# A change to a kernel

A Trainium2 kernel in raw Bass for eight cores. Each change is traced through the code before it is run; then its result is given, and at the end why.

## The inputs

From the reference program:

~~~python
D_MODEL = 2048
BATCH = 1
SEQ = 256
DEPTH = 1
NSA_HEADS = 16
NSA_KV_HEADS = 4
NSA_Q_PER_KV = NSA_HEADS // NSA_KV_HEADS
NSA_HEAD_DIM = 128
CMP_BLOCK = 32
CMP_STRIDE = 16
SLC_BLOCK = 64
SLC_TOP = 16
WINDOW = 512
Q_BLOCK = 128
ROPE_THETA = 500000.0
ROPE_DIM = NSA_HEAD_DIM // 4
SSM_D_INNER = D_MODEL
SSM_HEAD_DIM = 64
SSM_HEADS = SSM_D_INNER // SSM_HEAD_DIM
SSM_GROUPS = 4
SSM_HEADS_PER_GROUP = SSM_HEADS // SSM_GROUPS
SSM_STATE = 128
SSM_CONV = 4
SSM_CHUNK = 128
SSM_CONV_CH = SSM_D_INNER + 2 * SSM_GROUPS * SSM_STATE
PEER_HEADS = 8
PEER_N_KEYS = 128
PEER_N_EXPERTS = PEER_N_KEYS * PEER_N_KEYS
PEER_D_KEY = 256
PEER_TOPK = 16
TOKEN_BLOCK = 128
Q_COLS = NSA_HEADS * NSA_HEAD_DIM
KV_COLS = 3 * 2 * NSA_KV_HEADS * NSA_HEAD_DIM
NSA_GATE_COLS = 3 * NSA_HEADS
Z_COLS = SSM_D_INNER
XBC_COLS = SSM_CONV_CH
DT_COLS = SSM_HEADS
MERGE_COLS = 2 * D_MODEL
IN_SIZES = (Q_COLS, KV_COLS, NSA_GATE_COLS, Z_COLS, XBC_COLS, DT_COLS, MERGE_COLS)
EPS = 1e-6
~~~

The reference program's inputs, by name, type and shape, before any split over the cores:

~~~text
x: float32 [1, 256, 2048]
attn_norm: float32 [1, 2048]
w_in: float32 [1, 2048, 14416]
gate_bias: float32 [1, 2, 2048]
nsa_cmp_pos: float32 [1, 2, 32, 128]
nsa_cmp_w1: float32 [1, 2, 4096, 128]
nsa_cmp_b1: float32 [1, 2, 128]
nsa_cmp_w2: float32 [1, 2, 128, 128]
ssm_conv_w: float32 [1, 4, 3072]
ssm_conv_b: float32 [1, 3072]
ssm_dt_bias: float32 [1, 32]
ssm_a_log: float32 [1, 32]
ssm_d: float32 [1, 32]
ssm_norm: float32 [1, 2048]
w_branch_nsa: float32 [1, 2048, 2048]
w_branch_ssm: float32 [1, 2048, 2048]
w_out: float32 [1, 2048, 2048]
ffn_norm: float32 [1, 2048]
peer_w_q: float32 [1, 2048, 2048]
peer_sub_keys: float32 [1, 8, 2, 128, 128]
peer_u: float32 [1, 16384, 2048]
peer_v: float32 [1, 16384, 2048]
final_norm: float32 [2048]
~~~

## The kernel

This version passes the check below. Parts that the changes do not touch are left out, as marked.

~~~python
from contextlib import ExitStack
import numpy as np
import concourse.bass as bass
from concourse import mybir
from concourse.alu_op_type import AluOpType as ALU
ACT = mybir.ActivationFunctionType
AX = mybir.AxisListType
F32 = mybir.dt.float32
# ... lines 9 to 14 stand in the diff
KT = D // P
S = 256
ST = S // P
OWN = S // CORES
OWN_AT = S - OWN
J = P // OWN
COLS = D // J
EPS = 1e-6
NEG = -1e30
FLOOR = -3.0e38
HEADS, GROUPS, HD = 16, 4, 128
# ... lines 26 to 28 left out
NC = S // CS - CB // CS + 1
GN = GROUPS * NC
ROPE = HD // 4
THETA = 500000.0
SH, SHG, SPD = 32, 8, 64
CONV = 4
X_T, B_T = 16, 4
PH, NKEY, TOPK = 8, 128, 16
PASSES = PH // J
EXPERTS = PASSES * TOPK
PIECE = 2048
# ... lines 40 to 45 stand in the diff
T_MASK, T_CB, T_C01, T_TRI, T_QCOS, T_QSIN = 0, S, S + NC, S + 2 * NC, S + 2 * NC + ST * OWN, \
    S + 2 * NC + ST * OWN + ROPE // 2
T_END = T_QSIN + ROPE // 2
V_AN, V_CW, V_CBI, V_B1, V_POS, V_DTB, V_AL, V_D, V_W2 = 0, 16, 112, 136, 138, 202, 234, 266, 298
V_END = V_W2 + 2 * P
O_SN, O_FFN, O_FIN = range(3)
def stream_order():
    of = lambda kind, n=KT: [(kind, i) for i in range(n)]
    def spread_over(heavy, light):
# ... lines 55 to 72 left out
BEFORE_IN_BANK = {"mg0": "q", "c": "z", "mg1": "c", "bn": "mg0", "bs": "mg1", "wo": "bn", "wqa": "bs", "wqb": "wo"}
READ_BY = {"q": ("q_raw", 1), "z": ("z_ready", 1), "mg0": ("gate_ready", 1), "c": ("c_kept", 1), "mg1": ("gate_ready", 2),
           "bn": ("bn_gated", 1), "bs": ("bs_gated", 1), "wo": ("x2_ready", 1)}
FIRST_OUT = {"cmpk": 0, "cmpv": 4, "slck": 8, "wink": 12, "v": 16, "b": 20, "x": 24}
K_AT = {"cmpk": 0, "slck": 4, "wink": 8, "cmpv": 12}
def core_tables(core):
# ... lines 79 to 88 left out
    for st in range(ST):
        at = r[:, None] + st * P
        table[:, T_TRI + st * OWN:T_TRI + (st + 1) * OWN] = (at >= pad) & (at <= OWN_AT + np.arange(OWN)[None, :])
# ... lines 92 to 94 left out
    key_table = np.concatenate([np.tile(np.cos(ang), (2, 1)), np.concatenate([-np.sin(ang), np.sin(ang)])], axis=1)
# ... lines 96 to 99 left out
class Steps:
    def __init__(self, eng, sem):
        self.eng, self.sem, self.n = eng, sem, 0
    def mark(self, ins):
        self.n += 1
        ins.then_inc(self.sem, 1)
    def wait(self):
        self.eng.wait_ge(self.sem, self.n)
    def __call__(self, ins):
        self.mark(ins)
        self.wait()
    def apart(self, ins):
        self(ins)
        self.eng.nop(nofuse=True)
def build(nc, a):
    with ExitStack() as ctx:
        def sb(name, n, dt=F32, stack=ctx):
            return stack.enter_context(nc.sbuf_tensor(name + "_sb", [P, n], dt))
        def sem(name):
            return ctx.enter_context(nc.semaphore(name))
# ... lines 120 to 129 stand in the diff
        mT = sb("mT", ST * SH * OWN)
        vtok = sb("vtok", ST * 2 * 512)
        bT = kT[:, 0:B_T * S]
        conv_buf = sb("conv_buf", 2 * S)
        xs_buf = sb("xs_buf", 2 * S)
        c_T = sb("c_T", GROUPS * OWN)
        q_row, z_row, g0_row, g1_row, sq_row = (sb(n, COLS) for n in ("q_row", "z_row", "g0_row", "g1_row", "sq_row"))
        c_pre = q_row[:, 0:S]
        qT = sb("qT", 512)
        oT = qT
        late_rows = late[:, 0:4 * COLS]
        x2_row, h2_row, fT = (late[:, n * COLS:(n + 1) * COLS] for n in (4, 5, 6))
        kc, vc = sb("kc", GN), sb("vc", GROUPS * HD)
        dtT = conv_buf[:, 0:S]
        hid_row, hid = xs_buf[:, 0:P], xs_buf[:, P:P + 2 * GN]
        const, table, par = sb("const", C_END), sb("table", T_END), sb("par", V_END)
        dt_s = sb("dt_s", 64 * 9)
# ... lines 147 to 153 stand in the diff
        bank = [ctx.enter_context(nc.psum_tensor(f"bank{i}", [P, 512], F32)) for i in range(8)]
        ident, ones, tri, same = (const[:, c:c + P] for c in (C_IDENT, C_ONES, C_TRI, C_SAME))
        iota16 = const[:, C_IOTA:C_IOTA + 16]
        own_eye = ident[:, P - OWN:P]
        own_tri = table[:, T_TRI:T_TRI + ST * OWN]
        def own_par(k):
            return late_rows[:, k * COLS:(k + 1) * COLS]
        def slot_ap(n, width=PIECE):
            at = (n % SLOTS) * PIECE
            return ring[:, at:at + width]
        bias_rows = {"mg0": g0_row[0:J, :], "mg1": g1_row[0:J, :]}
        norm_rows = late[0:J, 4 * COLS:7 * COLS]
        own_sums = tok[:, 0:SH * OWN]
        placed = [tok[:, 2048:2048 + CB * GN], vtok[:, 0:CB * GN]]
        probs = [tok[:, b * 512:(b + 1) * 512] for b in range(2)]
        probs_T = [tok[:, 1024 + b * 512:1024 + (b + 1) * 512] for b in range(2)]
        cmp_probs, cmp_probs_T = tok[:, 2048:2048 + GN], tok[:, 2112:2112 + GROUPS * P]
        def sq_sum(c):
            return mT[:, (4 + c) * S:(5 + c) * S]
        def rot_tmp(n):
            return tok[0:ROPE, (n % 2) * 512:(n % 2 + 1) * 512]
# ... lines 175 to 183 stand in the diff
        v_step, a_step = sem("v_step"), sem("a_step")
        x_in = [sem(f"x_in{c}") for c in range(4)]
        E = {}
        def ev(name):
            if name not in E:
                E[name] = sem(name)
            return E[name]
        block = ctx.enter_context(nc.Block())
        def out_of(kind, i):
            return FIRST_OUT[kind] + i
        def lo_ap(n):
            at = (n % SLOTS) * PIECE
            return ring_lo[:, at:at + PIECE]
        def hi_of(m):
            return w_hi[:, (m % 2) * PIECE:(m % 2 + 1) * PIECE]
        def wait_used(eng, kind, i):
            eng.wait_ge(piece_used, AT[kind, i] + 1)
        def wait_product(eng, kind):
# ... lines 202 to 211 stand in the diff
            return (n - N_STREAM) // SLOTS + 1
        @block.sync
        def _(sp):
            for c in range(4):
                sp.dma_start(tok[:, c * 1024:(c + 1) * 1024], a["x_T"][:, c * 1024:(c + 1) * 1024]).then_inc(x_in[c], 16)
            for n, (kind, i) in enumerate(STREAM):
                if n >= SLOTS:
                    sp.wait_ge(piece_used, n - SLOTS + 1)
                width = KT * SMALL if kind == "small" else PIECE
                sp.dma_start(slot_ap(n, width), a[kind][i]).then_inc(landed[n % SLOTS], 16)
# ... lines 222 to 225 left out
        def _(pe):
            def use_piece(n):
                pe.wait_ge(landed[n % SLOTS], 16 * (n // SLOTS + 1))
# ... lines 229 to 233 left out
            def feature_tile(n, kind, i):
# ... lines 235 to 238 left out
                for part, (w, x) in enumerate(((hi, h_hi), (hi, h_lo), (lo, h_hi))):
                    if m == 0 and part == 1:
                        pe.wait_ge(ev("h_lo"), 4)
                    if part == 2:
                        pe.wait_ge(lo_ready, m + 1)
                    for k in range(KT):
                        if m == 0 and part == 0 and k % 4 == 0:
                            pe.wait_ge(ev("h_hi"), k // 4 + 1)
                        mm = pe.matmul(bank[o % 2][:, 0:S], w[:, k * P:(k + 1) * P], x[:, k * S:(k + 1) * S],
                                       start=(part == 0 and k == 0), stop=(part == 2 and k == KT - 1))
                mm.then_inc(piece_used, 1)
            def value_piece(n, i):
# ... lines 251 to 253 left out
                for part, (w, x) in enumerate(((hi, h_hi), (hi, h_lo), (lo, h_hi))):
                    if part == 2:
                        pe.wait_ge(lo_ready, m + 1)
                    for st in range(ST):
                        if quarter == 0 and part == 0:
                            wait_bank_read(out_of("v", 2 * b) + st)
                        for k in range(4):
                            kt = quarter * 4 + k
                            mm = pe.matmul(bank[st][:, :], x[:, kt * S + st * P:kt * S + (st + 1) * P],
                                           w[:, k * 512:(k + 1) * 512], start=(quarter == 0 and part == 0 and k == 0),
                                           stop=(quarter == 3 and part == 2 and k == 3))
# ... lines 265 to 267 left out
            def wait_own_bank_read(kind):
                if kind in BEFORE_IN_BANK:
                    name, count = READ_BY[BEFORE_IN_BANK[kind]]
                    pe.wait_ge(ev(name), count)
            def own_piece(n, kind, i, lhs, per=1):
                b, w, cols = own_bank(kind), slot_ap(n), COLS // per
# ... lines 274 to 276 left out
                for k in range(per):
                    kt = i * per + k
                    for j in range(J):
                        at = k * J * cols + j * cols
                        mm = pe.matmul(b[j * OWN:(j + 1) * OWN, 0:cols], lhs(kt), w[:, at:at + cols],
                                       start=(kt == 0), stop=(kt == KT - 1 and kind not in bias_rows))
# ... lines 283 to 328 left out
            def w1_piece(n, m):
# ... lines 330 to 333 left out
                for l in range(8):
                    at = m * 8 + l
# ... lines 336 to 339 left out
            def turn_hidden():
                pe.wait_ge(ev("hid_kept"), 2)
                pe.transpose(bank[6][:, 0:P], hid_row[:, :], ident).then_inc(ev("hid_turned"), 1)
# ... lines 343 to 360 left out
            def scores(g):
# ... lines 362 to 364 left out
                for b in range(2):
                    at = (K_AT[("slck", "wink")[b]] + g) * S
# ... lines 367 to 381 left out
            def attend(g):
# ... lines 383 to 385 left out
                for b in range(2):
                    for st in range(ST):
                        at = (b * ST + st) * 512 + g * P
# ... lines 389 to 400 left out
            def decay_sums():
# ... lines 402 to 405 left out
                pe.matmul(bank[4][:, 96:128], tri, dta[:, SH:2 * SH], start=False, stop=True).then_inc(ev("acs_sum"), 1)
# ... lines 407 to 451 left out
            def join_rows(x, out, done):
                pe.matmul(out[:, 0:1], same, x, start=True, stop=True).then_inc(done, 1)
            def turn_own_x(c):
                pe.wait_ge(x_in[c], 16)
                for q in range(KT // J):
                    at = (c * (KT // J) + q) * S
# ... lines 458 to 538 left out
            for i in range(KT):
# ... lines 540 to 543 left out
            for i in range(KT):
# ... lines 545 to 551 left out
            for s, kind in enumerate(("wqa", "wqb")):
                for i in range(8):
                    own_piece(AT[kind, i], kind, i, from_rows(fT), per=2)
                    if (kind, i) == ("wqa", 3):
                        for j in range(J):
                            rows = slice(j * OWN, (j + 1) * OWN)
                            pe.matmul(bank[(0, 1, 6, 7)[j]][:, :], same[rows, :], h2_row[rows, :], start=True, stop=True)\
# ... lines 559 to 566 left out
                for c in range(2):
                    for j in range(J):
                        at = ((s * J + j) * 2 + c) * NKEY
                        mm = pe.matmul(bank[5][j * OWN:(j + 1) * OWN, c * NKEY:(c + 1) * NKEY],
                                       qT[:, c * P + j * OWN:c * P + (j + 1) * OWN], sub_keys[:, at:at + NKEY],
                                       start=True, stop=True)
                mm.then_inc(ev("key_scores"), 1)
            pe.wait_ge(ev("h_rep_kept"), J)
            for j in range(J):
# ... lines 576 to 582 stand in the diff
                by_block = slot_ap(n).rearrange("p (h q j c) -> p h j q c", h=2, q=2, j=J)
# ... lines 584 to 598 stand in the diff
                pe.wait_ge(ev("x3_sq"), h + 1)
                mm = pe.matmul(bank[6][:, 0:1], same, stat[:, 80 + h:81 + h], start=(h == 0), stop=(h == 1))
                if h == 1:
                    mm.then_inc(ev("x3_sum"), 1)
            pe.wait_ge(ev("picked"), EXPERTS)
            for q in range(QUARTERS):
                last_quarter(q)
            join_half(0)
            join_half(1)
        @block.gpsimd
        def _(pool):
            pool.memset(ones, 1.0).then_inc(ev("shapes_made"), 1)
            pool.wait_ge(ev("shapes_made"), 1)
            pool.affine_select(ident, ones, pattern=[[-1, P]], compare_op=ALU.is_equal, fill=0.0, base=0,
                               channel_multiplier=1).then_inc(ev("shapes_made"), 1)
            pool.affine_select(tri, ones, pattern=[[1, P]], compare_op=ALU.is_ge, fill=0.0, base=0,
# ... lines 615 to 621 left out
            for c in range(4):
                pool.wait_ge(ev("h_ready"), c + 1)
                pool.tensor_copy(h_end[:, c * 256:(c + 1) * 256].rearrange("p (k t) -> p k t", k=4),
                                 tok[:, c * 1024:(c + 1) * 1024].rearrange("p (k t) -> p k t", k=4)[:, :, S - 64:S])\
# ... lines 626 to 630 left out
            for m, (kind, e) in enumerate(gathers):
                n = N_STREAM + m
                if kind == "u" and e % TOPK == 0:
                    pool.wait_ge(ev("expert_ready"), e // TOPK + 1)
                if m < SLOTS:
                    pool.wait_ge(piece_used, n - SLOTS + 1)
                else:
                    last_kind, last = gathers[m - SLOTS]
                    pool.wait_ge(ev("u_used" if last_kind == "u" else "v_used"), last + 1)
                if (kind, e) == ("v", EXPERTS - 1):
                    pool.wait_ge(ev("last_rows_ready"), 1)
                    for q in range(QUARTERS):
# ... lines 643 to 649 stand in the diff
                        .then_inc(gathered[n % SLOTS], 16)
        @block.scalar
        def _(act):
            st = Steps(act, a_step)
            act.dma_start(par[:, :], a["par"]).then_inc(ev("par_in"), 16)
            def copy(out, x):
                return act.activation(out, x, ACT.Copy)
            def root(src, count):
                act.wait_ge(ev(src), count)
                act.activation(stat[:, 2:3], stat[:, 1:2], ACT.Sqrt).then_inc(ev(src + "_root"), 1)
            for c in range(4):
                act.wait_ge(x_in[c], 16)
                act.activation(kT[:, c * 1024:(c + 1) * 1024], tok[:, c * 1024:(c + 1) * 1024], ACT.Square)\
# ... lines 663 to 666 left out
            act.activation(mT[:, S:2 * S], mT[:, 0:S], ACT.Sqrt).then_inc(ev("x_root"), 1)
            def split_hi(m):
                n = AT[HEAVY[m]]
                act.wait_ge(landed[n % SLOTS], 16 * (n // SLOTS + 1))
                if m >= 2:
                    wait_used(act, *HEAVY[m - 2])
                copy(hi_of(m), slot_ap(n)).then_inc(hi_ready, 1)
            split_hi(0)
            for c in range(4):
                act.wait_ge(ev("h_ready"), c + 1)
                copy(h_hi[:, c * 1024:(c + 1) * 1024], tok[:, c * 1024:(c + 1) * 1024]).then_inc(ev("h_hi"), 1)
            act.wait_ge(ev("own_x_turned"), 4)
            copy(own_x[:, :], bank[4][:, :]).then_inc(ev("own_x_kept"), 1)
            def keep_dt():
                wait_used(act, "small", 0)
                copy(dtT[:, :], bank[6][:, 0:S]).then_inc(ev("dt_kept"), 1)
                act.activation(gate[:, 0:12], bank[5][:, 0:12], ACT.Sigmoid).then_inc(ev("gates"), 1)
            def keep_tile(kind, i):
# ... lines 685 to 687 left out
                at = (K_AT[kind] + i) * S
                copy(kT[:, at:at + S], bank[out_of(kind, i) % 2][:, 0:S]).then_inc(tile_kept, 1)
            def keep_values(b):
                wait_used(act, "v", 4 * b + 3)
                for t in range(ST):
                    copy(vtok[:, (b * ST + t) * 512:(b * ST + t + 1) * 512], bank[t][:, :]).then_inc(tile_kept, 1)
# ... lines 694 to 704 left out
            def keep_x(i):
                act.wait_ge(ev("x_turned"), i + 1)
                copy(tok[:, :].rearrange("p (s f) -> p s f", s=ST)[:, :, i * P:(i + 1) * P],
                     bank[4 + i % 2][:, 0:S].rearrange("p (s f) -> p s f", s=ST)).then_inc(ev("x_kept"), 1)
            def exp_scores(g):
                act.wait_ge(ev("scored"), g + 1)
                for b in range(2):
                    part = probs[g % 2][:, b * S:(b + 1) * S]
                    act.activation(part, part, ACT.Exp, bias=stat[:, 16 + g * 2 + b:17 + g * 2 + b],
                                   accum_out=stat[:, 32 + g * 2 + b:33 + g * 2 + b]).then_inc(ev("exps"), 1)
            def keep_probs(g):
# ... lines 716 to 718 left out
                copy(probs_T[g % 2], bank[6][:, :]).then_inc(ev("probs_kept"), 1)
# ... lines 720 to 722 left out
            def keep_norms():
                for n in range(3):
                    act.wait_ge(ev("norm_spread"), n + 1)
                    copy(own_par(n), bank[(0, 1, 6)[n]][:, :]).then_inc(ev("norm_kept"), 1)
            for n, (kind, i) in enumerate(STREAM[:AT["bs", 0]]):
# ... lines 728 to 741 left out
                elif (kind, i) == ("q", 15):
                    wait_product(act, "q")
                    copy(q_row[:, :], own_bank("q")[:, :]).then_inc(ev("q_raw"), 1)
# ... lines 745 to 747 left out
                elif (kind, i) == ("c", 3):
                    wait_product(act, "c")
                    copy(c_pre[:, :], own_bank("c")[:, 0:S]).then_inc(ev("c_kept"), 1)
                if (kind, i) == ("slck", 1):
                    act.wait_ge(ev("dt_in"), 1)
                    act.activation(dt_s[:, 192:256], dt_s[:, 128:192], ACT.Exp, scale=-1.0).then_inc(ev("dt_exp"), 1)
                    act.activation(dt_s[:, 256:288], par[:, V_AL:V_AL + SH], ACT.Exp).then_inc(ev("dt_exp"), 1)
                elif (kind, i) == ("wink", 0):
                    wait_used(act, "w1", 3)
                    act.wait_ge(ev("hid_cleared"), 1)
                    for c in range(2):
                        rows = slice(c * 64, c * 64 + GN)
                        copy(hid_row[rows, :], bank[7][rows, 0:P]).then_inc(ev("hid_kept"), 1)
                    for t in range(ST):
                        act.wait_ge(ev("seg_ready"), t + 1)
                        half = mT[:, t * SH * OWN:(t + 1) * SH * OWN]
                        act.activation(half, half, ACT.Exp).then_inc(ev("decay"), 1)
                elif (kind, i) == ("wink", 2):
                    act.wait_ge(ev("hid_turned"), 1)
                    for c in range(2):
                        act.activation(hid[:, c * GN:(c + 1) * GN], bank[6][:, c * 64:c * 64 + GN], ACT.Gelu,
                                       bias=par[:, V_B1 + c:V_B1 + c + 1]).then_inc(ev("hid_ready"), 1)
                elif (kind, i) == ("v", 0):
                    act.wait_ge(ev("kc_done"), 1)
                    copy(kc[:, :], bank[7][:, 0:GN]).then_inc(ev("kc_kept"), 1)
                    act.wait_ge(ev("vc_done"), 1)
                    copy(vc[0:NC, :], bank[6][0:NC, :]).then_inc(ev("vc_kept"), 1)
                elif (kind, i) == ("mg0", 15):
                    gate_of("mg0", g0_row[:, :], 1)
                elif (kind, i) == ("v", 7):
                    act.wait_ge(ev("cmp_scored"), 1)
                    for g in range(GROUPS):
                        part = cmp_probs[:, g * NC:(g + 1) * NC]
                        act.activation(part, part, ACT.Exp, bias=stat[:, 48 + g:49 + g],
                                       accum_out=stat[:, 56 + g:57 + g]).then_inc(ev("cmp_exps"), 1)
                    exp_scores(0)
                elif (kind, i) == ("b", 0):
                    exp_scores(1)
                    act.wait_ge(ev("cmp_turned"), 1)
                    copy(cmp_probs_T[0:NC, :], bank[6][0:NC, :]).then_inc(ev("cmp_probs_kept"), 1)
# ... lines 788 to 797 left out
                elif (kind, i) == ("x", 2):
                    act.wait_ge(ev("attended"), GROUPS)
                    copy(oT[:, :], bank[7][:, :]).then_inc(ev("o_kept"), 1)
# ... lines 801 to 814 left out
            copy(fT, bank[4][:, :]).then_inc(ev("f_kept"), 1)
            act.wait_ge(ev("merged_turned"), 1)
            wait_product(act, "bs")
            copy(fT, bank[5][:, :]).then_inc(ev("f_kept"), 1)
# ... lines 819 to 821 left out
            copy(fT, bank[4][:, :]).then_inc(ev("f_kept"), 1)
            for j in range(J):
                act.wait_ge(ev("h_rep"), j + 1)
                copy(h_rep[:, j * COLS:(j + 1) * COLS], bank[(0, 1, 6, 7)[j]][:, :]).then_inc(ev("h_rep_kept"), 1)
            for s, kind in enumerate(("wqa", "wqb")):
                wait_product(act, kind)
                copy(q_row[:, 0:2 * P], own_bank(kind)[:, 0:2 * P]).then_inc(ev("pq_kept"), 1)
                act.wait_ge(ev("pq_turned"), s + 1)
                if s == 1:
                    act.wait_ge(ev("key_scores"), s)
                copy(qT[:, 0:2 * P], bank[4][:, 0:2 * P]).then_inc(ev("pqT_kept"), 1)
# ... lines 833 to 845 stand in the diff
                act.activation(sq_row[:, h * S:(h + 1) * S], bank[h][:, 0:S], ACT.Square,
                               accum_out=stat[:, 80 + h:81 + h]).then_inc(ev("x3_sq"), 1)
            root("x3_var", 1)
        @block.vector
        def _(v):
            st = Steps(v, v_step)
            def inverse_root(var, root, tmp, out):
                st(v.reciprocal(out, root))
                st(v.tensor_tensor(tmp, out, out, ALU.mult))
                st(v.tensor_tensor(tmp, tmp, var, ALU.mult))
                st(v.tensor_scalar(tmp, tmp, -0.5, 1.5, ALU.mult, ALU.add))
                st(v.tensor_tensor(out, out, tmp, ALU.mult))
            def row_rstd(total, n, name):
                v.tensor_scalar(stat[:, 1:2], total, 1.0 / n, EPS, ALU.mult, ALU.add).then_inc(ev(name), 1)
# ... lines 860 to 864 left out
            st(v.tensor_reduce(same[:, 0:OWN], ident.rearrange("p (j t) -> p t j", j=J), AX.X, ALU.add))
            v.tensor_copy(same[:, OWN:P].rearrange("p (j t) -> p j t", j=J - 1),
                          same[:, 0:OWN].unsqueeze(1).broadcast_to([P, J - 1, OWN])).then_inc(ev("same_made"), 1)
            for c in range(4):
                v.wait_ge(ev("sq_ready"), c + 1)
                v.tensor_reduce(sq_sum(c), kT[:, c * 1024:(c + 1) * 1024].rearrange("p (k t) -> p t k", k=4), AX.X, ALU.add)\
# ... lines 871 to 873 left out
                for k in range(4 * c, 4 * c + 4):
                    st.mark(v.tensor_scalar(tok[:, k * S:(k + 1) * S], tok[:, k * S:(k + 1) * S],
# ... lines 876 to 878 left out
            v.tensor_scalar(mT[:, 0:S], bank[7][:, 0:S], 1.0 / D, EPS, ALU.mult, ALU.add).then_inc(ev("x_var"), 1)
            v.wait_ge(ev("x_var"), 1)
            v.wait_ge(ev("x_root"), 1)
            r1 = mT[:, 3 * S:4 * S]
            inverse_root(mT[:, 0:S], mT[:, S:2 * S], mT[:, 2 * S:3 * S], r1)
            def split_h(c):
                v.wait_ge(ev("h_hi"), c + 1)
                at = slice(c * 1024, (c + 1) * 1024)
                v.tensor_tensor(h_lo[:, at], tok[:, at], h_hi[:, at].bitcast(F32), ALU.subtract).then_inc(ev("h_lo"), 1)
            def split_lo(m):
                n = AT[HEAVY[m]]
                v.wait_ge(hi_ready, m + 1)
                v.tensor_tensor(lo_ap(n), slot_ap(n), hi_of(m).bitcast(F32), ALU.subtract).then_inc(lo_ready, 1)
            for c in range(4):
                x = tok[:, c * 1024:(c + 1) * 1024].rearrange("p (k t) -> p k t", k=4)
                v.tensor_tensor(x, x, r1.unsqueeze(1).broadcast_to([P, 4, S]), ALU.mult).then_inc(ev("h_ready"), 1)
# ... lines 895 to 902 left out
            def dt_bias():
                v.wait_ge(ev("dt_turned"), 1)
                st(v.tensor_tensor(by_tile(dt), by_tile(bank[4][:, 0:64]),
                                   par[:, V_DTB:V_DTB + SH].unsqueeze(1).broadcast_to([P, ST, SH]), ALU.add))
                st(v.tensor_scalar(s_, dt, -1.0, None, ALU.mult))
                v.tensor_tensor(mag, dt, s_, ALU.max).then_inc(ev("dt_in"), 1)
            def softplus():
                v.wait_ge(ev("dt_exp"), 2)
                st(v.tensor_scalar(s_, u, 2.0, None, ALU.add))
# ... lines 912 to 914 left out
                st(v.tensor_scalar(acc, s2, 1.0 / 17, 1.0 / 15, ALU.mult, ALU.add))
# ... lines 916 to 935 left out
            def segments():
                v.wait_ge(ev("own_acs"), 1)
                for t in range(ST):
                    for half in range(2):
                        h0 = half * SH // 2
                        at = t * SH * OWN + half * 512
# ... lines 942 to 953 left out
            def rope_k(n):
                if n == 0:
# ... lines 956 to 958 left out
                    v.wait_ge(ev("h_lo"), 4)
# ... lines 960 to 971 left out
                v.tensor_tensor(k, k, other, ALU.add).then_inc(ev("k_roped"), 1)
            def place(c):
# ... lines 974 to 980 left out
                for r in range(CB // CS):
                    pos = par[:, V_POS + c * CB + r * CS:V_POS + c * CB + (r + 1) * CS]
                    for g in range(GROUPS):
                        ins = v.tensor_tensor(out[:, r * CS:(r + 1) * CS, g, :], chunks[:, :, g, r:r + NC],
                                              pos.unsqueeze(2).broadcast_to([P, CS, NC]), ALU.add)
                ins.then_inc(ev("placed"), 1)
            def rope_q():
# ... lines 988 to 998 left out
                v.tensor_tensor(x2, tmp[:, 2], tmp[:, 3], ALU.add).then_inc(ev("q_roped"), 1)
# ... lines 1000 to 1004 left out
            def cmp_score():
# ... lines 1006 to 1010 left out
                v.tensor_reduce(stat[:, 48:52], c3, AX.X, ALU.max, negate=True).then_inc(ev("cmp_scored"), 1)
# ... lines 1012 to 1021 left out
            def score(g):
# ... lines 1023 to 1029 left out
                v.tensor_reduce(stat[:, 16 + 2 * g:18 + 2 * g], p3, AX.X, ALU.max, negate=True).then_inc(ev("scored"), 1)
            def prob(g):
# ... lines 1032 to 1036 left out
                v.tensor_tensor(p3, p3, w.unsqueeze(2).broadcast_to([P, 2, S]), ALU.mult).then_inc(ev("probs"), 1)
            def conv(tile, n, o):
# ... lines 1039 to 1046 left out
                for back in range(1, CONV):
                    ins = v.scalar_tensor_tensor(out[:, back:S], u[:, 0:S - back], w(CONV - 1 - back), out[:, back:S],
# ... lines 1049 to 1052 left out
            def conv_c():
                v.wait_ge(ev("c_turned"), 1)
                for g in range(GROUPS):
                    tile = X_T + B_T + g
                    out, at = c_T[:, g * OWN:(g + 1) * OWN], (g % 2) * P + (g // 2) * 64 + OWN
# ... lines 1058 to 1065 left out
            def mixing():
# ... lines 1067 to 1076 left out
                for t in range(ST):
                    m = mT[:, t * SH * OWN:(t + 1) * SH * OWN].rearrange("p (g h t) -> p g h t", g=GROUPS, h=SHG)
                    ins = v.tensor_tensor(m, m, cb[:, t * P:(t + 1) * P].rearrange("p (g t) -> p g t", g=GROUPS)
# ... lines 1080 to 1084 left out
                last = mT[:, (ST - 1) * SH * OWN:ST * SH * OWN]
                v.tensor_tensor(last, last, skip, ALU.add).then_inc(ev("m_ready"), 1)
# ... lines 1087 to 1140 left out
            v.tensor_tensor(g0_row[:, :], g0_row[:, :], own_bank("bn")[:, :], ALU.mult).then_inc(ev("bn_gated"), 1)
# ... lines 1142 to 1154 left out
            v.tensor_tensor(g1_row[:, :], g1_row[:, :], g0_row[:, :], ALU.add).then_inc(ev("merged"), 1)
            wait_product(v, "wo")
            v.wait_ge(ev("own_x_kept"), 1)
            v.tensor_tensor(x2_row, own_bank("wo")[:, :], own_x[:, :], ALU.add).then_inc(ev("x2_ready"), 1)
            v.wait_ge(ev("x2_ready"), 1)
            v.tensor_tensor_reduce(out=sq_row[:, :], in0=x2_row, in1=x2_row, scale=1.0, scalar=0.0,
                                   op0=ALU.mult, op1=ALU.add, accum_out=stat[:, 0:1]).then_inc(ev("x2_sq"), 1)
# ... lines 1162 to 1165 left out
            sc, sc2, cand, cand2, eq, eq2 = (top[:, n * 256:(n + 1) * 256] for n in range(6))
            sv, sif = top[:, 1536:1568], top[:, 1568:1600]
            si = top[:, 1600:1632].bitcast(U32)
            best, pos = top[:, 1632:1648], top[:, 1648:1664].bitcast(U32)
            pa, pb = top[:, 1664:1680].bitcast(U32), top[:, 1680:1696].bitcast(U32)
            paf, pbf = top[:, 1696:1712], top[:, 1712:1728]
            key0, key1, total = top[:, 1728:1744], top[:, 1744:1760], top[:, 1760:1761]
            mat = lambda x: x.rearrange("p (k a) -> p k a", k=TOPK)
            rows = lambda x: x.unsqueeze(2).broadcast_to([P, TOPK, TOPK])
            cols = lambda x: x.unsqueeze(1).broadcast_to([P, TOPK, TOPK])
            def choose(s):
# ... lines 1177 to 1182 left out
                for x, y, val, at in halves:
                    st.mark(v.max(val[:, 0:8], x))
                st.wait()
                v.nop(nofuse=True)
                for x, y, val, at in halves:
                    st.mark(v.max_index(at[:, 0:8], val[:, 0:8], x))
                    st.mark(v.match_replace(y, val[:, 0:8], x, FLOOR))
                st.wait()
                v.nop(nofuse=True)
                for x, y, val, at in halves:
                    st.mark(v.max(val[:, 8:16], y))
                st.wait()
                v.nop(nofuse=True)
                for x, y, val, at in halves:
                    st.mark(v.max_index(at[:, 8:16], val[:, 8:16], y))
                st.apart(v.tensor_tensor(mat(cand), rows(sv[:, 0:16]), cols(sv[:, 16:32]), ALU.add))
                st.mark(v.tensor_copy(sif, si))
                st.apart(v.max(best[:, 0:8], cand))
                st.mark(v.max_index(pos[:, 0:8], best[:, 0:8], cand))
# ... lines 1202 to 1204 left out
                st.mark(v.tensor_scalar(pa, pos, 4, None, ALU.logical_shift_right))
                st(v.tensor_scalar(pb, pos, 15, None, ALU.bitwise_and))
                st.mark(v.tensor_copy(paf, pa))
                st(v.tensor_copy(pbf, pb))
                both = ((paf, eq, key0), (pbf, eq2, key1))
                for place_, e, _ in both:
                    st.mark(v.tensor_tensor(mat(e), rows(place_), cols(iota16), ALU.is_equal))
                st.wait()
                for c, (_, e, _) in enumerate(both):
                    st.mark(v.tensor_tensor(mat(e), mat(e), cols(sif[:, c * 16:(c + 1) * 16]), ALU.mult))
                st.wait()
                for _, e, key in both:
                    st.mark(v.tensor_reduce(key, mat(e), AX.X, ALU.add))
# ... lines 1218 to 1223 stand in the diff
                    for q in range(QUARTERS):
                        ins = v.tensor_scalar(last_rows[:, q:q + 1], total, float(QUARTERS), float(q), ALU.mult, ALU.add)
                    ins.then_inc(ev("last_rows_ready"), 1)
                g = choice_gate[:, s * TOPK:(s + 1) * TOPK]
                v.tensor_scalar(g, best, best[:, 0:1], None, ALU.subtract).then_inc(ev("choice_in"), 1)
# ... lines 1229 to 1235 stand in the diff
                v.tensor_tensor_reduce(out=slot_ap(n), in0=slot_ap(n), in1=h_rep, scale=1.0, scalar=0.0,
# ... lines 1237 to 1255 stand in the diff
                                        ALU.mult))
            v.wait_ge(ev("x3_sum"), 1)
            v.tensor_scalar(stat[:, 1:2], bank[6][:, 0:1], 1.0 / D, EPS, ALU.mult, ALU.add).then_inc(ev("x3_var"), 1)
            v.wait_ge(ev("x3_var"), 1)
            v.wait_ge(ev("x3_var_root"), 1)
            var, y, tmp = stat[:, 1:2], stat[:, 4:5], stat[:, 3:4]
            st(v.reciprocal(y, stat[:, 2:3]))
# ... lines 1263 to 1269 stand in the diff
    return w.reshape(KT // per, per, P, -1).transpose(0, 2, 1, 3).reshape(KT // per, P, -1)
def columns(x):
    return x.reshape(-1, P).T
def spread(x):
    return np.broadcast_to(x, (P, x.shape[-1]))
def lay_out(x, attn_norm, w_in, gate_bias, nsa_cmp_pos, nsa_cmp_w1, nsa_cmp_b1, nsa_cmp_w2, ssm_conv_w, ssm_conv_b,
            ssm_dt_bias, ssm_a_log, ssm_d, ssm_norm, w_branch_nsa, w_branch_ssm, w_out, ffn_norm, peer_w_q,
            peer_sub_keys, peer_u, peer_v, final_norm):
    at = np.cumsum([0, HEADS * HD, 6 * GROUPS * HD, 3 * HEADS, D, (X_T + 2 * B_T) * P, SH, 2 * D])
    q, kv, gates, z, xbc, dt, merge = (w_in[0][:, at[n]:at[n + 1]] for n in range(7))
# ... lines 1280 to 1282 left out
    par = np.concatenate([
        columns(attn_norm[0]), cw.transpose(2, 1, 0).reshape(P, -1), columns(ssm_conv_b[0]), nsa_cmp_b1[0].T,
        nsa_cmp_pos[0].transpose(2, 0, 1).reshape(P, 2 * CB), spread(ssm_dt_bias[0]), spread(ssm_a_log[0]),
        spread(ssm_d[0]), nsa_cmp_w2[0].transpose(1, 0, 2).reshape(P, 2 * P)], axis=1)
    assert par.shape[1] == V_END
    shared = {
        "small": row_tiles(np.concatenate([dt, gates], axis=1), KT),
# ... lines 1290 to 1292 left out
        "w1": nsa_cmp_w1[0].reshape(2, 4, 8, P, P).transpose(1, 3, 2, 0, 4).reshape(4, P, PIECE),
# ... lines 1294 to 1299 left out
        "peer_v": peer_v[0].reshape(-1, J, QUARTERS, P).transpose(0, 2, 1, 3).reshape(-1, D),
        "sub_keys": peer_sub_keys[0].transpose(3, 0, 1, 2).reshape(P, 2 * PH * NKEY),
        "par": par,
        "blocks": (np.arange(J)[:, None] == np.arange(P)[None, :] // OWN).astype(np.float32),
        "row_par": np.concatenate([p.reshape(J, COLS) for p in (gate_bias[0, 0], gate_bias[0, 1], ssm_norm[0], ffn_norm[0],
                                                                final_norm)], axis=1),
# ... lines 1306 to 1308 left out
    for core in range(CORES):
        table, key_table = core_tables(core)
        seen = np.concatenate([np.zeros((OWN_AT - core * OWN, D), np.float32), x[0][:(core + 1) * OWN]])
        each.append({"x": np.ascontiguousarray(seen.T.reshape(KT, P, S).transpose(1, 0, 2).reshape(P, KT * S)),
# ... lines 1313 to 1315 left out
def kernel(**inputs):
# ... lines 1317 to 1322 left out
    a.update({n: d[n] for n in ("par", "peer_u", "peer_v", "sub_keys", "row_par", "table", "key_table", "blocks")})
# ... lines 1324 to 1329 left out
~~~

## The check

Each version is built for the chip and then run in the instruction-level simulator with its race detector on. The run must end, and the outputs must be finite and agree with the reference within bounds. A version can fail by a data race, a semaphore race, a deadlock, NaN or inf, wrong values, a read of memory that it has not written, or a refusal by the build. The simulator fills memory that was never written with NaN and refuses most reads of bytes that still belong to an earlier tile. The race detector takes semaphore waits and drains, with what follows from them, as order. Queue order serves between TensorE's matmuls and transposes, except in the row-tile case below; on another engine it does not order a compute instruction's write after an earlier compute instruction's read, whatever the distance. It also counts as data races, when nothing orders them, two engines on one PSUM bank and 32-partition quadrant, reads included; two matmuls from different row tiles of one tiling mode into one bank and quadrant; and two Pool instructions in which different Q7 cores both read or both write the same 16 partitions, the cores being counted from each operand's start partition. A wait on an engine's compute instruction covers its earlier compute instructions. Most reads of SBUF or PSUM bytes last written under another tensor's name are refused, padding included.

## Change 1, to the kernel above

~~~diff
--- before.py
+++ after.py
@@ -9,6 +9,8 @@
 F32R = mybir.dt.float32r
 U32 = mybir.dt.uint32
 I32 = mybir.dt.int32
+I16 = mybir.dt.int16
+BF16 = mybir.dt.bfloat16
 P = 128
 CORES = 8
 D = 2048
@@ -40,6 +42,10 @@
 SLOTS = 9
 SMALL = SH + 3 * HEADS
 QUARTERS, QUARTER = 4, 512
+SHARED = EXPERTS - 2
+LEAD = 12
+PICKS = 16
+PARTS = 3
 AFTER_X = 10
 C_IDENT, C_ONES, C_TRI, C_SAME, C_IOTA = 0, P, 2 * P, 3 * P, 4 * P
 C_END = C_IOTA + 16
@@ -120,10 +126,11 @@
         with ExitStack() as as_rounded:
             ring_lo = sb("ring_lo", SLOTS * PIECE, F32R, as_rounded)
             h_hi = sb("h_hi", KT * S, F32R, as_rounded)
+            w_hi = sb("w_hi", 2 * PIECE, F32R, as_rounded)
+            h_lo = sb("h_lo", KT * S, F32R, as_rounded)
         ring = sb("ring", SLOTS * PIECE)
         late = sb("late", KT * S)
-        w_hi = sb("w_hi", 2 * PIECE, F32R)
-        h_lo = sb("h_lo", KT * S, F32R)
+        equal = [sb(f"equal{n}", 4 * PIECE, BF16) for n in range(2)]
         h_end = sb("h_end", KT * 64)
         tok = sb("tok", ST * D)
         kT = sb("kT", KT * S)
@@ -147,7 +154,13 @@
         key_table, blocks = sb("key_table", 2 * S), sb("blocks", P)
         stat = sb("stat", 160)
         own_x = sb("own_x", COLS)
-        pick = sb("pick", 4 * OWN)
+        pick = g0_row
+        id_f, id_low, weight = sb("id_f", EXPERTS), sb("id_low", EXPERTS), sb("weight", EXPERTS)
+        rest, count = sb("rest", 2 * EXPERTS), sb("count", EXPERTS)
+        v_rows = sb("v_rows", EXPERTS, I32)
+        parts = sb("parts", PARTS * EXPERTS, BF16)
+        shares = sb("shares", 4 * PARTS * OWN, BF16)
+        tri_short = sb("tri_short", P, BF16)
         gate = sb("gate", 64)
         expert, last_rows = sb("expert", EXPERTS, I32), sb("last_rows", QUARTERS, I32)
         dot, act_row, choice_gate = sb("dot", EXPERTS), sb("act_row", EXPERTS), sb("choice_gate", EXPERTS)
@@ -175,9 +188,11 @@
         h_rep = kT[:, 0:D]
         top = kT[:, D:2 * D]
         sub_keys = vtok
+        ids_diag = [tok[:, s * 2048:(s + 1) * 2048] for s in range(PASSES)]
+        ids_all = mT[:, 0:EXPERTS * P // 2].bitcast(I16)
+        unread = top.bitcast(BF16)
         landed = [sem(f"landed{k}") for k in range(SLOTS)]
         gathered = [sem(f"gathered{k}") for k in range(SLOTS)]
-        last_in = [sem(f"last_in{q}") for q in range(QUARTERS)]
         piece_used = sem("piece_used")
         hi_ready, lo_ready = sem("hi_ready"), sem("lo_ready")
         tile_kept = sem("tile_kept")
@@ -202,10 +217,17 @@
             wait_used(eng, kind, LAST[kind])
         def own_bank(kind):
             return bank[BANK_OF[kind]]
-        gathers = [("u", 0)]
-        for e in range(1, EXPERTS):
-            gathers += [("u", e), ("v", e - 1)]
-        gathers.append(("v", EXPERTS - 1))
+        gathers = [("u", e) for e in range(LEAD)]
+        for e in range(EXPERTS):
+            gathers.append(("v", e))
+            if e + LEAD < EXPERTS:
+                gathers.append(("u", e + LEAD))
+        def pick_ap(e):
+            return pick[:, (e % PICKS) * OWN:(e % PICKS + 1) * OWN]
+        def share_ap(e):
+            return shares[:, (e % 4) * PARTS * OWN:(e % 4 + 1) * PARTS * OWN]
+        def sum_ap(e):
+            return bank[2 + e // 5][:, (e % 5) * PARTS * OWN:(e % 5 + 1) * PARTS * OWN]
         def gather_no(kind, e):
             return N_STREAM + gathers.index((kind, e))
         def gather_round(n):
@@ -576,7 +598,22 @@
                 for h in range(2):
                     pe.matmul(bank[h][j * OWN:(j + 1) * OWN, 0:S], ident[:, j * OWN:(j + 1) * OWN],
                               x2_row[:, h * S:(h + 1) * S], start=True, stop=False)
-            for e in range(EXPERTS - 1):
+            def spread_ids(p):
+                pe.wait_ge(ev("ids_diag"), p + 1)
+                for c in range(4):
+                    n = p * 4 + c
+                    if n >= 2:
+                        pe.wait_ge(ev("ids_kept"), n - 1)
+                    pe.matmul(bank[6 + n % 2][:, :], ones, ids_diag[p][:, c * 512:(c + 1) * 512], start=True, stop=True)\
+                      .then_inc(ev("ids_spread"), 1)
+            def push(e):
+                pe.wait_ge(ev("equal_made"), e + 1)
+                pe.wait_ge(ev("shares_made"), e + 1)
+                for later in range(e, SHARED):
+                    mm = pe.matmul(sum_ap(later), equal[e % 2][:, (later - e) * P:(later - e + 1) * P], share_ap(e),
+                                   start=(e == 0 and later % 5 == 0), stop=True, skip_group_check=True)
+                mm.then_inc(ev("pushed"), 1)
+            def add_rows(e):
                 n = gather_no("v", e)
                 pe.wait_ge(gathered[n % SLOTS], 16 * gather_round(n))
                 pe.wait_ge(ev("picked"), e + 1)
@@ -584,15 +621,24 @@
                 for h in range(2):
                     for j in range(J):
                         mm = pe.matmul(bank[h][j * OWN:(j + 1) * OWN, 0:S].rearrange("p (q c) -> p q c", q=2),
-                                       pick[:, (e % 4) * OWN:(e % 4 + 1) * OWN], by_block[:, h, j], start=False, stop=False)
+                                       pick_ap(e), by_block[:, h, j], start=False, stop=False)
                 mm.then_inc(ev("v_used"), 1)
+            spread_ids(0)
+            spread_ids(1)
+            for e in range(LEAD - 2):
+                push(e)
+            for e in range(EXPERTS - 1):
+                add_rows(e)
+                if e + LEAD - 2 < SHARED:
+                    push(e + LEAD - 2)
             def last_quarter(q):
                 e = EXPERTS - 1
-                pe.wait_ge(last_in[q], 16)
+                n = gather_no("v", e) + q
+                pe.wait_ge(gathered[n % SLOTS], 16 * gather_round(n))
                 for j in range(J):
                     at = q * QUARTER + j * P
                     mm = pe.matmul(bank[q // 2][j * OWN:(j + 1) * OWN, (q % 2) * P:(q % 2 + 1) * P],
-                                   pick[:, (e % 4) * OWN:(e % 4 + 1) * OWN], slot_ap(gather_no("v", e))[:, at:at + P],
+                                   pick_ap(e), slot_ap(gather_no("v", e))[:, at:at + P],
                                    start=False, stop=(q % 2 == 1))
                 mm.then_inc(ev("quarter_done"), 1)
             def join_half(h):
@@ -643,7 +689,13 @@
                         pool.indirect_dma_start(slot_ap(n)[:, q * QUARTER:(q + 1) * QUARTER], None,
                                                 a["peer_v"].rearrange("e (q c) -> (e q) c", q=QUARTERS),
                                                 bass.IndirectOffsetOnAxis(ap=last_rows[:, q:q + 1], axis=0))\
-                            .then_inc(last_in[q], 16)
+                            .then_inc(gathered[(n + q) % SLOTS], 16)
+                elif kind == "v" and e < SHARED:
+                    pool.wait_ge(ev("v_rows_ready"), e + 1)
+                    pool.indirect_dma_start(slot_ap(n), None, a["peer_v"],
+                                            bass.IndirectOffsetOnAxis(ap=v_rows[:, e:e + 1], axis=0),
+                                            bounds_check=NKEY * NKEY - 1, oob_is_err=False)\
+                        .then_inc(gathered[n % SLOTS], 16)
                 else:
                     pool.indirect_dma_start(slot_ap(n), None, a["peer_" + kind],
                                             bass.IndirectOffsetOnAxis(ap=expert[:, e:e + 1], axis=0))\
@@ -833,13 +885,45 @@
                 if s == 0:
                     act.wait_ge(ev("choice_in"), 1)
                     act.activation(choice_gate[:, 0:TOPK], choice_gate[:, 0:TOPK], ACT.Exp).then_inc(ev("choice_exp"), 1)
-            for e in range(EXPERTS):
-                if e == EARLY:
-                    act.wait_ge(ev("choice_in"), 2)
-                    act.activation(choice_gate[:, TOPK:2 * TOPK], choice_gate[:, TOPK:2 * TOPK], ACT.Exp)\
-                       .then_inc(ev("choice_exp"), 1)
+            def act_of(e):
                 act.wait_ge(ev("u_used"), e + 1)
                 act.activation(act_row[:, e:e + 1], dot[:, e:e + 1], ACT.Gelu).then_inc(ev("acted"), 1)
+            def weight_parts(e):
+                part = lambda n: parts[:, e * PARTS + n:e * PARTS + n + 1]
+                left = [weight[:, e:e + 1], rest[:, 2 * e:2 * e + 1], rest[:, 2 * e + 1:2 * e + 2]]
+                act.wait_ge(ev("acted"), e + 1)
+                act.wait_ge(ev("gates_kept"), e // TOPK + 1)
+                st(act.activation(left[0], act_row[:, e:e + 1], ACT.Copy, scale=choice_gate[:, e:e + 1]))
+                for n in range(PARTS - 1):
+                    st(copy(part(n), left[n]))
+                    st(act.activation(left[n + 1], part(n), ACT.Identity, bias=left[n], scale=-1.0))
+                copy(part(PARTS - 1), left[PARTS - 1]).then_inc(ev("parts_ready"), 1)
+            def keep_ids(p):
+                for c in range(4):
+                    n = p * 4 + c
+                    act.wait_ge(ev("ids_spread"), n + 1)
+                    copy(ids_all[:, n * 512:(n + 1) * 512], bank[6 + n % 2][:, :]).then_inc(ev("ids_kept"), 1)
+            def count_equal(e):
+                act.wait_ge(ev("equal_made"), e + 1)
+                n = (SHARED - e) * P
+                act.activation(unread[:, 0:n], equal[e % 2][:, 0:n], ACT.Copy, accum_out=count[:, e:e + 1])\
+                   .then_inc(ev("counted"), 1)
+            def weigh(e):
+                act_of(e)
+                if e < SHARED:
+                    weight_parts(e)
+            weigh(0)
+            act.wait_ge(ev("choice_in"), 2)
+            act.activation(choice_gate[:, TOPK:2 * TOPK], choice_gate[:, TOPK:2 * TOPK], ACT.Exp)\
+               .then_inc(ev("choice_exp"), 1)
+            keep_ids(0)
+            keep_ids(1)
+            weigh(1)
+            weigh(2)
+            for e in range(SHARED):
+                if e + 3 < EXPERTS:
+                    weigh(e + 3)
+                count_equal(e)
             act.activation(stat[:, 5:6], ones[:, 0:1], ACT.Sqrt)
             for h in range(2):
                 act.wait_ge(ev("quarter_done"), 2 * h + 2)
@@ -1218,6 +1302,7 @@
                 st.wait()
                 v.scalar_tensor_tensor(expert[:, s * TOPK:(s + 1) * TOPK], key0, float(NKEY), key1, ALU.mult, ALU.add)\
                  .then_inc(ev("expert_ready"), 1)
+                st(v.scalar_tensor_tensor(id_f[:, s * TOPK:(s + 1) * TOPK], key0, float(NKEY), key1, ALU.mult, ALU.add))
                 if s == PASSES - 1:
                     st(v.scalar_tensor_tensor(total, key0[:, TOPK - 1:TOPK], float(NKEY), key1[:, TOPK - 1:TOPK],
                                               ALU.mult, ALU.add))
@@ -1229,7 +1314,44 @@
                 v.wait_ge(ev("choice_exp"), s + 1)
                 st(v.tensor_reduce(total, g, AX.X, ALU.add))
                 st(v.reciprocal(total, total))
-                st(v.tensor_scalar(g, g, total, None, ALU.mult))
+                v.tensor_scalar(g, g, total, None, ALU.mult).then_inc(ev("gates_kept"), 1)
+                v.wait_ge(ev("gates_kept"), s + 1)
+            def diag_of_ids(s):
+                ids = id_f[:, s * TOPK:(s + 1) * TOPK]
+                st.mark(v.tensor_scalar(id_low[:, s * TOPK:(s + 1) * TOPK], ids, float(NKEY * NKEY), None, ALU.subtract))
+                v.tensor_tensor(ids_diag[s].rearrange("p (k q) -> p k q", k=TOPK),
+                                ident.unsqueeze(1).broadcast_to([P, TOPK, P]), ids.unsqueeze(2).broadcast_to([P, TOPK, P]),
+                                ALU.mult).then_inc(ev("ids_diag"), 1)
+            def compare(e):
+                if e == 0:
+                    v.wait_ge(ev("ids_kept"), 4 * PASSES)
+                if e >= 2:
+                    v.wait_ge(ev("pushed"), e - 1)
+                    v.wait_ge(ev("counted"), e - 1)
+                n = (SHARED - e) * P
+                st(v.tensor_scalar(equal[e % 2][:, 0:n], ids_all[:, e * P:e * P + n], id_f[:, e:e + 1], None, ALU.is_equal))
+                v.tensor_tensor(equal[e % 2][:, 0:P], equal[e % 2][:, 0:P], tri_short[:, :], ALU.mult)\
+                 .then_inc(ev("equal_made"), 1)
+            def row_or_none(e):
+                v.wait_ge(ev("counted"), e + 1)
+                v.scalar_tensor_tensor(v_rows[:, e:e + 1], count[:, e:e + 1], float(NKEY * NKEY), id_low[:, e:e + 1],
+                                       ALU.mult, ALU.add).then_inc(ev("v_rows_ready"), 1)
+            def share_out(e):
+                v.wait_ge(ev("parts_ready"), e + 1)
+                if e >= 4:
+                    v.wait_ge(ev("pushed"), e - 3)
+                part = parts[:, e * PARTS:(e + 1) * PARTS]
+                v.tensor_tensor(share_ap(e).rearrange("p (n t) -> p n t", n=PARTS),
+                                same[:, 0:OWN].unsqueeze(1).broadcast_to([P, PARTS, OWN]),
+                                part.unsqueeze(2).broadcast_to([P, PARTS, OWN]), ALU.mult).then_inc(ev("shares_made"), 1)
+            def pick_sum(e):
+                v.wait_ge(ev("pushed"), e + 1)
+                v.wait_ge(ev("counted"), e + 1)
+                if e >= PICKS:
+                    v.wait_ge(ev("v_used"), e - PICKS + 1)
+                st(v.tensor_reduce(pick_ap(e), sum_ap(e).rearrange("p (n t) -> p t n", n=PARTS), AX.X, ALU.add))
+                v.scalar_tensor_tensor(pick_ap(e), count[:, e:e + 1].broadcast_to([P, OWN]), 1.0, pick_ap(e),
+                                       ALU.is_equal, ALU.mult).then_inc(ev("picked"), 1)
             def u_dot(e):
                 n = gather_no("u", e)
                 v.wait_ge(gathered[n % SLOTS], 16 * gather_round(n))
@@ -1237,19 +1359,31 @@
                                        op0=ALU.mult, op1=ALU.add, accum_out=dot[:, e:e + 1]).then_inc(ev("u_used"), 1)
             def pick_own(e):
                 v.wait_ge(ev("acted"), e + 1)
-                if e >= 4:
-                    v.wait_ge(ev("v_used"), e - 3)
-                v.tensor_scalar(pick[:, (e % 4) * OWN:(e % 4 + 1) * OWN], same[:, 0:OWN], act_row[:, e:e + 1],
+                v.wait_ge(ev("v_used"), e - PICKS + 1)
+                v.tensor_scalar(pick_ap(e), same[:, 0:OWN], act_row[:, e:e + 1],
                                 choice_gate[:, e:e + 1], ALU.mult, ALU.mult).then_inc(ev("picked"), 1)
+            st.mark(v.tensor_copy(tri_short[:, :], tri))
             choose(0)
+            diag_of_ids(0)
             v.wait_ge(ev("h_rep_kept"), J)
-            for e in range(EXPERTS):
-                if e == EARLY:
-                    choose(1)
-                u_dot(e)
+            u_dot(0)
+            choose(1)
+            diag_of_ids(1)
+            u_dot(1)
+            u_dot(2)
+            for e in range(SHARED):
+                if e + 3 < EXPERTS:
+                    u_dot(e + 3)
                 if e > 0:
-                    pick_own(e - 1)
-            pick_own(EXPERTS - 1)
+                    row_or_none(e - 1)
+                compare(e)
+                if e > 0:
+                    pick_sum(e - 1)
+                share_out(e)
+            row_or_none(SHARED - 1)
+            pick_sum(SHARED - 1)
+            for e in range(SHARED, EXPERTS):
+                pick_own(e)
             for h in range(2):
                 v.wait_ge(ev("x3_sq"), h + 1)
                 st.mark(v.tensor_tensor(x2_row[:, h * S:(h + 1) * S], bank[h][:, 0:S], own_par(O_FIN)[:, h * S:(h + 1) * S],
@@ -1263,7 +1397,6 @@
             st(v.scalar_tensor_tensor(tmp, y, var, y, ALU.mult, ALU.mult))
             st(v.tensor_scalar(tmp, tmp, -0.5, 1.5, ALU.mult, ALU.add))
             v.tensor_scalar(h2_row, x2_row, y, tmp, ALU.mult, ALU.mult).then_inc(ev("out_ready"), 1)
-EARLY = 3
 def feature_tiles(w):
     return w.reshape(KT, P, -1, P).transpose(2, 1, 0, 3).reshape(-1, P, KT * P)
 def row_tiles(w, per):
~~~

### Trace

1. Hunks in diff order.
 - dtypes I16, BF16; SHARED = 30, LEAD = 12, PICKS = 16, PARTS = 3.
 - `w_hi`, `h_lo` go into `as_rounded`; `equal[0..1]` are placed after `late`.
 - `pick = g0_row`; small tensors `id_f` to `tri_short`.
 - `ids_diag` on tok, `ids_all` on mT, `unread` on top; the `last_in` semaphores go.
 - New gather order; `sum_ap` in banks 2 to 7.
 - PE: `spread_ids` (banks 6, 7), `push`, `add_rows`, and `last_quarter` on `gathered`.
 - Pool: bounded v gathers; the four quarter gathers raise `gathered[(n + q) % SLOTS]`.
 - ACT: `weigh`, `keep_ids`, `count_equal`.
 - DVE: `diag_of_ids`, `compare`, `row_or_none`, `share_out`, `pick_sum`, a new loop; EARLY goes.

2. Sizes. OWN = 32, J = 4, PASSES = 2, EXPERTS = 32, COLS = 512. as_rounded holds 73728 + 16384 + 16384 + 16384 bytes; ring, late, equal0 and equal1 are 73728 + 16384 + 16384 + 16384, so each lies on its counterpart. Total: those 122880; h_end 4096, tok 16384, kT 16384, mT 8192, vtok 8192, conv and xs 4096, c_T 512, rows 10240, qT 2048, kc 240, vc 2048, const 2112, table 1528, par 2216, dt_s 2304, key_table 2048, blocks 512, stat 640, own_x 2048, gate 256, expert and last_rows 144, dot group 384. That makes 209504. The new tensors are 384 + 256 + 128 + 128 + 192 + 768 + 256 = 2112, giving 211616. The Trainium skill's SBUF page leaves about 208 KiB, 212992. It fits with about 1,200 bytes over, enough for small padding.

3. Reused bytes. Does `equal[0]` overwrite `w_hi` too soon? `compare(0)` waits `ids_kept` 8, from ACT after `ids_spread`, from PE after every heavy matmul. Ordered. It writes columns 0:3840 before PE or ACT reads them. `unread` covers top; `count_equal(0)` waits `equal_made` 1, after `choose(1)` in DVE order, so no read of top remains. mT and tok are rewritten behind the same chain. `g0_row` holds 16 × 32 = 512 columns, exactly `pick`.

4. The meaning. `ids_all[p, k*128+q]` is row q's id in slot k. `compare(e)` marks equal ids in slots e..29, with tri inside slot e, so each row counts itself and later copies. count is 1 only at the last copy. `v_rows` = count·16384 + id − 16384: the id for 1, at least 16384 otherwise, beyond `bounds_check`. A skipped row keeps old slot bytes: can these be unwritten or of another name? The u gathers m = 0..8 fill all nine ring slots completely under `ring` first. `pick_sum` multiplies by count == 1, so finite stale data meets zero. int16 holds 16383; three bf16 parts rebuild the weight closely. Values hold.

5. PSUM. For e = 0, later = 0, 5, .., 25 start banks 2..7; other columns find clear bits and overwrite; later pushes add. By the Trainium skill's PSUM page this is the one-`first_mm` idiom on disjoint columns. Do DVE reads collide with PE? `pick_sum(e)` waits `pushed` e+1. `push(e+1)` waits `shares_made` e+2, marked by `share_out(e+1)`, issued after `pick_sum(e)`. Trip e = 4: bank 2 is read between push 4 and push 5. Last: `pick_sum(29)` follows push 29. Banks 6 and 7 change from ids to sums only after `ids_kept` 8. No conflict.

6. Deadlock. `v_k` is gather 12 + 2k for k ≤ 19, and `u_{12+k}` is 13 + 2k; v20..v31 are m = 52..63. Middle trip e = 16: `u_dot(19)` needs u19 (m = 27), hence gathers[18] = v3 used, hence `picked` 4 from trip 4. `pick_sum(15)` needs push 15, behind `add_rows(5)`, hence v5 (m = 22), hence u12 (m = 13) used, done in trip 9. ACT: `weigh(e + 3)` follows `u_dot(e + 3)`, and `share_out(e)` finds its parts made. No cycle appears.

7. WAW and WAR. Are two `count_equal` writes of `unread` ordered on ACT? `count_equal(e)` waits `compare(e)`, which follows `row_or_none(e - 1)` and its wait for `counted` e. Ordered. `shares` turn over in 4 behind `pushed`; `equal` in 2 behind `pushed` and `counted`; `pick` in 16 behind `v_used`. `choose(1)` reuses top after the self-wait on `gates_kept` 1, which covers the earlier DVE instructions.

8. The quarter semaphores. n = N_STREAM + 63. The lines are `.then_inc(gathered[(n + q) % SLOTS], 16)` and `pe.wait_ge(gathered[n % SLOTS], 16 * gather_round(n))` with q added. The numbers m = 63, 64, 65, 66 give round 8. Their semaphores were last raised by m = 54, 55, 56, 57, that is v22, v23, v24, v25, each taking round 7, threshold 112. Totals agree.

9. Is the earlier use finished when each quarter is issued? The pool's wait for m = 63 is for gathers[54]: `v_used` 23, so `add_rows(22)` is done. That frees the slot and covers q = 0. For q = 1, v23 must have landed or its PE wait passed. `last_rows_ready` comes from `choose(1)`, far earlier. The gathers m = 61 and 62 wait `v_used` 21 and 22; `v_rows_ready` 30 needs counts only. DVE's `pick_own(31)` waits `v_used` 16, and nothing on the pool waits for it. So nothing holds quarters 1 to 3 until `add_rows(23)`, `(24)`, `(25)` have passed.

10. The consequence. On the semaphore of m = 55, the count starts at 96. v23 and quarter 1 both add 16 in flight, and PE's wait for 112 in `add_rows(23)` can be met partly by quarter 1's increments while rows of v23 are missing. The Trainium skill's DMA page states just this for two DMAs in flight sharing one semaphore, and that SDMA engines finish independently; pool issue order does not close it. The removed `last_in[q]` semaphores had no such sharing. v24 and v25 have the same fault with quarters 2 and 3.

11. Remaining places. New operands are legal: GpSimd touches no PSUM, bf16 meets bf16 in `push`, and DVE inputs start at partition 0. `tri_short` is written before `compare(0)`, behind its mark and a later `st` wait.

12. Weighing. Space, banks, values and progress close. The one open place is the reuse of `gathered` by the last three quarters: their increments are unordered with PE's waits for v23 to v25 on every schedule. A semaphore race is the forecast; the remaining doubt is whether the checker takes increments from one pool queue as ordered.

Verdict before the run: it fails with a semaphore race (chance of passing: 20 in 100).

### Result

The version failed with a semaphore race.

~~~text
SemaphoreRace: PE (I-4497) waits for semaphore $111 gathered2 >= 112, which can be met by Pool (I-4873) (incremented it to 112) and also by Pool (I-4915) (incremented it to 128): on hardware the wait may pass after either.
~~~

## Trying a fix

Steps 9 and 10 found this fault. `gathered2` at 112 is the round-7 PE wait in one of `add_rows(23)` to `(25)`; Pool's I-4873 brings that count, I-4915 is the last expert's quarter. Each quarter must follow PE's release of its semaphore's previous gather; `v_used` already supplies this.

~~~diff
--- before.py
+++ after.py
@@ -687,4 +687,5 @@
                     pool.wait_ge(ev("last_rows_ready"), 1)
                     for q in range(QUARTERS):
+                        pool.wait_ge(ev("v_used"), gathers[m - SLOTS + q][1] + 1)
                         pool.indirect_dma_start(slot_ap(n)[:, q * QUARTER:(q + 1) * QUARTER], None,
                                                 a["peer_v"].rearrange("e (q c) -> (e q) c", q=QUARTERS),
~~~

At m = 63 the waits ask for `v_used` 23, 24, 25 and 26. PE raises each after its own wait for 112, so the increments to 128 are ordered after it. All four gathers were issued earlier and `add_rows(25)` needs nothing later from Pool, so no cycle arises. Space and semaphore totals stay. The remaining risk is a fault that this race hid, such as skipped rows or the values of the shared sums. Chance of passing: 81 in 100.

The patched version passed the check.

The patched version passed. With the named race removed, no other fault shows; it was not run on a chip. The patch cures the race: each quarter's increments now follow PE's wait on that semaphore. It keeps every part of the change; quarters 1, 2 and 3 are now issued only after the adds of v23, v24 and v25 respectively. The try's "must follow PE's release" is stricter than the race requires: an order after the increments that PE's wait counts would also remove it. For quarter 0 it repeats the `v_used` 23 that Pool has already waited for. The numbers in the try hold.

## Why change 1 failed

A chip could be harmed: the Trainium skill's DMA page says that with two DMAs in flight on one semaphore a wait can pass before the earlier one has landed, so PE could read stale rows (not run). An uncounted increment is safe when ordered after the wait, or after the increments it counted. Before the change `last_in[q]` protected these lines, with one semaphore for each quarter.

The trace in hindsight. The forecast was right, and by the right cause: steps 8 and 10 hold, and so does the conclusion of step 9; these decide the case. Steps 3 and 9 have a false detail, and step 5 has a loose label. Its "Trip e = 4: bank 2 is read between push 4 and push 5" is true of `pick_sum(4)`, but that call runs in loop trip 5; in loop trip 4 it is `pick_sum(3)` that runs, between push 3 and push 4. The order it argues for holds. Step 9 says that `v_rows_ready` 30 "needs counts only", but on DVE `row_or_none(29)` comes after `pick_sum(28)`, which waits for `pushed` 29, and `push(28)` follows `add_rows(18)`; that is still short of `add_rows(23)`, so the conclusion stands. Step 3 puts the rewriting of tok behind the `ids_kept` chain, but `diag_of_ids` writes tok before `ids_spread`, so its order comes from earlier waits, which are not all printed. The open doubt of step 12 is settled: the checker does not take increments from one pool queue as ordered. Step 3 also rests partly on unprinted matmul lines. The patched version passed, so the check found no fault in the space, banks, values and progress that the trace had closed.

To carry over. When a change moves a DMA from its own semaphore onto a rotating one, check that each new DMA's increments are ordered after the consumer's wait for that semaphore's previous round, or after the increments which that wait counts. A wait for one slot's previous round, placed ahead of a loop that raises several slots' semaphores, does not by itself cover slots whose previous round is consumed later.
